# A change to a kernel

A Trainium2 kernel in raw Bass. Each change is traced through the code before it is run; then its result is given, and at the end why.

## The inputs

From the reference program:

~~~python
D_MODEL = 1024
BATCH = 1
SEQ = 256
DEPTH = 2
GRID_W = 64
CTX_LEN = 256
N_MIXERS = 2
N_HEADS = 16
N_KV_HEADS = 4
HEAD_DIM = 64
GROUP = N_HEADS // N_KV_HEADS
Q_WIDTH = N_HEADS * HEAD_DIM
KV_WIDTH = N_KV_HEADS * HEAD_DIM
WINDOW = 128
BLOCK = 128
SPAN = BLOCK + 2 * WINDOW
ROPE_BASE = 10000.0
AXIS_DIM = HEAD_DIM // 2
FOURIER_GROUPS = 4
FOURIER_GROUP_CH = D_MODEL // FOURIER_GROUPS
D_FF = 2816
N_MOD = 9
LN_EPS = 1e-5
ALPHA = (2.0 * DEPTH) ** 0.25
BETA = (8.0 * DEPTH) ** -0.25
NEG_INF = -1e30
N_ATTN_LAYERS = (DEPTH + N_MIXERS - 1) // N_MIXERS
N_FOURIER_LAYERS = (DEPTH + N_MIXERS - 2) // N_MIXERS
CHUNK = GRID_W
N_EVEN = (DEPTH + 1) // 2
N_ODD = DEPTH // 2
EPS = 1e-6
GDN_HEADS = 4
GDN_DK = 128
GDN_DV = 128
GDN_QK = GDN_HEADS * GDN_DK
GDN_V = GDN_HEADS * GDN_DV
SHORT_CONV = 3
GLA_HEADS = 4
GLA_DK = 64
GLA_DV = 128
GLA_QK = GLA_HEADS * GLA_DK
GLA_V = GLA_HEADS * GLA_DV
GLA_GATE_RANK = 16
GLA_GATE_TAU = 16.0
AB_WIDTH = sum(AB_SIZES)
HY_ORDER = 2
def setup_inputs(seed=0):
    out = dict(first_inputs(seed))
    for name, value in second_inputs(seed + 1).items():
        if name != "x":
            out[name + "_2"] = value
    return out
def setup_inputs(seed=0):
    import zlib
    import numpy as np
    out = dict(_drawn_inputs(seed))
    spreads = {}
    factors = {'mod_b': 3.771,
     'attn_bqkv': 8.0,
     'attn_sink': 8.0,
     'c_ctx_2': 3.108,
     'norm1_w_2': 7.355,
     'norm2_w_2': 7.185,
     'gdn_norm_w_2': 8.0,
     'gla_gate_b_2': 8.0,
     'gla_norm_w_2': 8.0,
     'hy_pos_b1_2': 8.0,
     'hy_pos_b2_2': 8.0,
     'hy_pos_b3_2': 7.248,
     'hy_freq_2': 8.0,
     'final_norm_w_2': 2.817}
    for name, (base, spread) in spreads.items():
        noise = np.random.default_rng([zlib.crc32(name.encode()), seed]).standard_normal(out[name].shape)
        drawn = base * np.exp(spread * noise) if base else spread * noise
        out[name] = jnp.asarray(drawn.astype(out[name].dtype))
    for name, factor in factors.items():
        out[name] = (out[name] * factor).astype(out[name].dtype)
    return out
~~~

## The kernel

This version passes the check below. Parts that the changes do not touch are left out, as marked.

~~~python
import math
import numpy as np
import concourse.bass as bass
from concourse import mybir
from contextlib import ExitStack, contextmanager
F32 = mybir.dt.float32
F32R = mybir.dt.float32r
U32 = mybir.dt.uint32
ALU = mybir.AluOpType
ACT = mybir.ActivationFunctionType
AX = mybir.AxisListType
P = 128
D = 1024
DT = D // P
T = 256
TT = T // P
# ... lines 17 to 22 left out
LN_EPS, RMS_EPS = 1e-5, 1e-6
ALPHA = 4.0 ** 0.25
NEG = -1e30
CK = 64
class Counter:
    def __init__(self, sem):
        self.sem, self.base, self.pending = sem, 0, 0
    def advance(self, n):
        self.base += n
class Steps:
    def __init__(self, eng, counter):
        self.eng, self.counter, self.n = eng, counter, 0
# ... lines 35 to 38 left out
    def end(self):
        self.counter.pending += self.n
class Core:
    def __init__(self, nc, ctx, weights, plan):
        self.nc, self.ctx, self.weights = nc, ctx, weights
        self.counters = {}
        self.plan = plan
        self.at = 0
# ... lines 47 to 53 left out
        self.ps = [ctx.enter_context(nc.psum_tensor(f"bank{b}", [P, 512], F32)) for b in range(8)]
    def sb(self, name, shape, dt=F32):
        return self.ctx.enter_context(self.nc.sbuf_tensor(name, shape, dt))
    def counter(self, name):
        if name not in self.counters:
            self.counters[name] = Counter(self.ctx.enter_context(self.nc.semaphore(name)))
        return self.counters[name]
    @contextmanager
    def block(self):
        with self.nc.Block() as block:
            yield block
        for s in self.counters.values():
            s.base, s.pending = s.base + s.pending, 0
    def acc(self, j):
        return self.ps[j // 2][:, (j % 2) * T:(j % 2) * T + T]
    def load(self, sp, i, slot):
        if self.last_in[slot] is not None:
            sp.wait_ge(self.used.sem, self.last_in[slot] + 1)
        sp.dma_start(self.wbuf[:, slot, :], self.weights[i, :, :]).then_inc(self.loaded[slot].sem, 16)
        self.last_in[slot] = i
        self.loads[slot] += 1
# ... lines 75 to 108 left out
def ffn(core, h, f, m=0):
    nc, used = core.nc, core.used
    wsplit, hs, hids, sg, tmp, side = f["wsplit"], f["hs"], f["hids"], f["sg"], f["tmp"], f["side"]
# ... lines 112 to 123 left out
    with core.block() as block:
        @block.sync
        def _(sp):
            core.load_ahead(sp)
# ... lines 128 to 170 left out
        def _(act):
            for k in range(DT):
                nc.scalar.copy(hs[:, 0, k, :], h[:, k, :]).then_inc(h_hi.sem, 1)
            def hi(c, place, r=0, first=False):
# ... lines 175 to 177 left out
                nc.scalar.copy(wsplit[:, c % S, 0, :], raw).then_inc(split_hi.sem, 1)
# ... lines 179 to 199 left out
        def _(dve):
# ... lines 201 to 204 left out
            def lo(c, place, r=0):
# ... lines 206 to 209 left out
            def gate(p, par, t, freed=None):
# ... lines 211 to 217 left out
                nc.vector.tensor_copy(hids[:, par, t, 0, :], tmp[:, t, :]).then_inc(hid_hi.sem, 1)
# ... lines 219 to 243 left out
            with dve.Fori(0, rounds) as r:
                for q in range(6):
# ... lines 246 to 248 left out
                    lo(8 + q, place_dve(q), r)
# ... lines 250 to 252 left out
            lo(32, rounds * body + place_dve(0))
            gate(PAIRS - 1, 0, 1, mbase + 3 * (PAIRS - 1) - 1)
            modulation_products(10 * m, rounds * body + place_dve(0) + 1)
    split_hi.advance(3 * PAIRS), multiplied.advance(3 * PAIRS)
    h_hi.advance(DT), h_split.advance(DT)
    for x in (silu_ready, gated, hid_hi, hid_ready):
# ... lines 259 to 290 stand in the diff
            last = core.nc.tensor.matmul(out, w[:, k * 2 * P + j * P:k * 2 * P + j * P + P], h[:, k, :],
                                         start=(k == 0), stop=(k == DT - 1))
    return last
def linear(core, h, name="linear"):
    nc, used = core.nc, core.used
    with core.block() as block:
        @block.sync
        def _(sp):
            core.load_ahead(sp)
        @block.tensor
        def _(pe):
            for c in range(4):
                w = core.chunk(pe, c)
                linear_tiles(core, pe, w, h, [core.acc(2 * c), core.acc(2 * c + 1)]).then_inc(used.sem, 1)
    core.stage_done()
def modulation(core, cpad, bias, mod, first, nch, partial):
    nc, used = core.nc, core.used
    parts_ready, turned = core.counter("mod_partial_copied"), core.counter("mod_turned")
    finished = core.counter("mod_finished")
    with core.block() as block:
        @block.sync
        def _(sp):
            core.load_ahead(sp)
        @block.tensor
        def _(pe):
            def turn(n):
# ... lines 317 to 321 left out
                last.then_inc(turned.sem, 1)
            for n in range(nch):
# ... lines 324 to 326 left out
                for k in range(DT):
                    g = k % 4
                    last = nc.tensor.matmul(core.ps[4 + n % 2][32 * g:32 * g + 32, 0:2 * P], cpad[:, k, :],
                                            w[:, k * 2 * P:(k + 1) * 2 * P], start=(k < 4), stop=(k >= 4),
                                            tile_position=(0, 32 * g))
# ... lines 332 to 336 left out
        def _(act):
            for n in range(nch):
                act.wait_ge(used.sem, used.base + n + 1)
                if n >= 2:
                    act.wait_ge(turned.sem, turned.base + n - 1)
                nc.scalar.copy(partial[:, n % 2, :], core.ps[4 + n % 2][:, 0:2 * P]).then_inc(parts_ready.sem, 1)
        @block.vector
        def _(dve):
            dve.wait_ge(turned.sem, turned.base + nch)
            at = slice(2 * first, 2 * (first + nch))
            nc.vector.tensor_tensor(mod[:, at, :], core.ps[7][:, 0:4 * nch].rearrange("p (m i) -> p m i", i=2),
                                    bias[:, at].unsqueeze(2).broadcast_to([P, 2 * nch, 2]),
                                    ALU.add).then_inc(finished.sem, 1)
    parts_ready.advance(nch), turned.advance(nch), finished.advance(1)
    core.stage_done()
def layer_norm(core, x, gate, g, b, y_modulation, h, diff, sq, rstd):
# ... lines 353 to 357 left out
    with core.block() as block:
        @block.tensor
        def _(pe):
            for j in range(DT):
                pe.wait_ge(mixed.sem, mixed.base + j + 1)
                last = nc.tensor.matmul(mean, core.ones_mean[:, :], x[:, j, :], start=(j == 0), stop=(j == DT - 1))
            last.then_inc(mean_done.sem, 1)
            for j in range(DT):
                pe.wait_ge(sq_done.sem, sq_done.base + j + 1)
                last = nc.tensor.matmul(var, core.ones_mean[:, :], sq[:, j, :], start=(j == 0), stop=(j == DT - 1))
            last.then_inc(var_done.sem, 1)
        def modulate(dve, j):
            scale, shift = y_modulation
            dve.wait_ge(x_done.sem, x_done.base + j + 1)
            nc.vector.tensor_scalar(h[:, j, :], x[:, j, :], scale[:, j:j + 1], shift[:, j:j + 1],
                                    ALU.mult, ALU.add).then_inc(h_done.sem, 1)
        @block.vector
        def _(dve):
            for j in range(DT):
                nc.vector.scalar_tensor_tensor(x[:, j, :], core.acc(j), gate[:, j:j + 1], x[:, j, :],
                                               ALU.mult, ALU.add).then_inc(mixed.sem, 1)
# ... lines 379 to 382 left out
            nc.vector.reciprocal(rstd[:, :], rstd[:, :]).then_inc(rstd_done.sem, 1)
# ... lines 384 to 391 left out
        def _(act):
# ... lines 393 to 396 left out
            nc.scalar.activation(rstd[:, :], var, ACT.Sqrt, bias=core.ln_eps).then_inc(rstd_done.sem, 1)
            for j in range(DT):
                act.wait_ge(unit_done.sem, unit_done.base + j + 1)
                nc.scalar.activation(x[:, j, :], diff[:, j, :], ACT.Identity, scale=g[:, j:j + 1],
                                     bias=b[:, j:j + 1]).then_inc(x_done.sem, 1)
# ... lines 402 to 405 left out
def rms_norm(core, x, gate, scale, shift, h, sq, rstd):
# ... lines 407 to 410 left out
    with core.block() as block:
        @block.tensor
        def _(pe):
            for j in range(DT):
                pe.wait_ge(sq_done.sem, sq_done.base + j + 1)
                last = nc.tensor.matmul(ms, core.ones_mean[:, :], sq[:, j, :], start=(j == 0), stop=(j == DT - 1))
            last.then_inc(var_done.sem, 1)
        @block.vector
        def _(dve):
            if gate is not None:
                for j in range(DT):
                    nc.vector.scalar_tensor_tensor(x[:, j, :], core.acc(j), gate[:, j:j + 1], x[:, j, :],
                                                   ALU.mult, ALU.add).then_inc(mixed.sem, 1)
            dve.wait_ge(rstd_done.sem, rstd_done.base + 1)
            nc.vector.reciprocal(rstd[:, :], rstd[:, :]).then_inc(rstd_done.sem, 1)
# ... lines 426 to 429 left out
        def _(act):
# ... lines 431 to 435 left out
            nc.scalar.activation(rstd[:, :], ms, ACT.Sqrt, bias=core.rms_eps).then_inc(rstd_done.sem, 1)
            for j in range(DT):
                act.wait_ge(unit_done.sem, unit_done.base + j + 1)
                nc.scalar.activation(h[:, j, :], sq[:, j, :], ACT.Identity, scale=scale[:, j:j + 1],
                                     bias=0.0 if shift is None else shift[:, j:j + 1]).then_inc(h_done.sem, 1)
# ... lines 441 to 444 left out
def attention(core, h, hc, out, a):
    nc, used = core.nc, core.used
    q, kk, v, tmp = a["q"], a["k"], a["v"], a["tmp"]
    bq, bk = core.col("bq"), core.col("bk")
    projected, biased = core.counter("attn_projected"), core.counter("attn_biased")
    turned, roped = core.counter("attn_rotated"), core.counter("attn_roped")
    with core.block() as block:
        @block.sync
        def _(sp):
            core.load_ahead(sp)
# ... lines 455 to 471 left out
        def _(dve):
# ... lines 473 to 478 left out
            for s in range(2):
                for t in range(2):
                    nc.vector.tensor_scalar(kk[:, s, t, :], core.ps[4 + s][:, t * T:t * T + T], bk[:, t:t + 1],
                                            None, ALU.add).then_inc(biased.sem, 1)
            dve.wait_ge(used.sem, used.base + 6)
            for s in range(2):
                for t in range(TT):
                    nc.vector.tensor_tensor(v[:, s, t, :], core.ps[6 + s][:, t * T:t * T + T], a["bv"][:, :],
                                            ALU.add).then_inc(biased.sem, 1)
    core.stage_done()
    biased.advance(DT + 8)
    with core.block() as block:
        pairs = [q[:, 2 * t:2 * t + 2, :] for t in range(DT // 2)] + [kk[:, 0, :, :]]
        flat = lambda x: x.rearrange("p a t -> p (a t)")
        @block.tensor
        def _(pe):
            for n, x in enumerate(pairs):
                nc.tensor.matmul(core.ps[n][:, :], a["swap"][:, :], flat(x), start=True, stop=True)\
                    .then_inc(turned.sem, 1)
        @block.vector
        def _(dve):
            step = Steps(dve, roped)
            both = lambda x: x.unsqueeze(1).broadcast_to([P, 2, T])
            for n, x in enumerate(pairs):
                dve.wait_ge(turned.sem, turned.base + n + 1)
                step(nc.vector.tensor_tensor(tmp[:, :, :], core.ps[n][:, :].rearrange("p (a t) -> p a t", a=2),
                                             both(a["sin"]), ALU.mult))
                step(nc.vector.tensor_tensor(x, x, both(a["cos"]), ALU.mult))
                step(nc.vector.tensor_tensor(x, x, tmp[:, :, :], ALU.add))
            step.end()
    turned.advance(len(pairs))
    scores_ready, masked, max_ready = core.counter("attn_scores"), core.counter("attn_masked"), core.counter("attn_max")
    exp_done, p_ready, p_turned = core.counter("attn_exp"), core.counter("attn_p_ready"), core.counter("attn_p_turned")
    pt_ready, pv_done, o_copied = core.counter("attn_pt_ready"), core.counter("attn_pv_done"), core.counter("attn_o_copied")
    dsteps = core.counter("attn_dve_steps")
# ... lines 514 to 544 stand in the diff
                for c in range(4):
                    last = nc.tensor.matmul(core.ps[4 + t % 2][64 * e:64 * e + 64, b * P:b * P + P],
# ... lines 547 to 552 stand in the diff
            def top(u):
# ... lines 554 to 577 stand in the diff
        def _(act):
            def copy_out(t):
                act.wait_ge(pv_done.sem, pv_done.base + 4 * t + 4)
                nc.scalar.copy(out[:, t, :], core.ps[4 + t % 2][:, 0:T]).then_inc(o_copied.sem, 1)
            def turn_back(u):
                act.wait_ge(p_turned.sem, p_turned.base + u + 1)
                if u >= 2:
                    act.wait_ge(pv_done.sem, pv_done.base + u - 1)
                nc.scalar.copy(pt[:, u % 2, :], core.ps[2 + u % 2][:, :]).then_inc(pt_ready.sem, 1)
            for u in range(N):
# ... lines 588 to 597 stand in the diff
                        copy_out((u - 1) // 4 - 1)
            turn_back(N - 1)
            copy_out(DT - 2), copy_out(DT - 1)
    for s in (scores_ready, masked, max_ready, exp_done, p_ready, p_turned, pt_ready, pv_done):
        s.advance(N)
    o_copied.advance(DT)
def fourier(core, h, out, cs, uv):
# ... lines 605 to 607 left out
    G = D // 256
# ... lines 609 to 639 left out
        def _(act):
            for n in range(2 * G):
                g, t = n // 2, n % 2
                act.wait_ge(uv_ready.sem, uv_ready.base + n + 1)
                if g >= 2:
                    act.wait_ge(f_ready.sem, f_ready.base + g - 1)
                nc.scalar.copy(uv[:, g % 2, t, :, :].rearrange("p a n -> p (a n)"), core.ps[2 * (g % 2) + t][:, :])\
                    .then_inc(uv_copied.sem, 1)
        @block.vector
        def _(dve):
            for g in range(G):
                dve.wait_ge(f_ready.sem, f_ready.base + g + 1)
                nc.vector.tensor_copy(out[:, 2 * g:2 * g + 2, :].rearrange("p m t -> p (m t)"),
                                      core.ps[4 + g % 2][:, :]).then_inc(f_copied.sem, 1)
    uv_ready.advance(2 * G), uv_copied.advance(2 * G), f_ready.advance(G), f_copied.advance(G)
NG = 4
TK = 2 * TT
def ab_project(core, h, hc, b):
    nc, used = core.nc, core.used
    raw, qkv = b["raw"], b["qkv"]
    copied, conv, small, convd = (core.counter(n) for n in ("ab_copied", "ab_conv_steps", "ab_small_ready", "ab_conv_done"))
    padded, smalls = core.counter("ab_padded"), core.counter("ab_small_copied")
    with core.block() as block:
        @block.sync
        def _(sp):
            core.load_ahead(sp)
        @block.tensor
        def _(pe):
            def free(n):
                if n >= 8:
                    pe.wait_ge(copied.sem, copied.base + n - 7)
            n = 0
            for c in range(14):
                w = core.chunk(pe, c)
                if c in (10, 11):
                    for src in (hc, h):
# ... lines 676 to 680 left out
                        last.then_inc(used.sem if src is h else small.sem, 1)
                        n += 1
                else:
                    for src in ((hc, h) if c in (0, 1, 2, 3, 9) else (h,)):
                        free(n)
                        last = linear_tiles(core, pe, w, src, [core.ps[n % 8][:, 0:T], core.ps[n % 8][:, T:2 * T]])
                        last.then_inc(used.sem if src is h else small.sem, 1)
# ... lines 688 to 709 left out
        def _(act):
            for n, (c, src, nctx) in enumerate(order):
# ... lines 712 to 717 left out
                nc.scalar.copy(destination(c, src), core.ps[n % 8][:, :].rearrange("p (a t) -> p a t", a=2))\
                    .then_inc(copied.sem, 1)
# ... lines 720 to 723 left out
        def _(dve):
# ... lines 725 to 730 left out
            for i in range(20):
                c, src = (i // 2, 0) if i < 8 else ((4 + (i - 8) // 2, 1) if i < 12 else ((i - 12) // 2, 1))
                tile = i + 4 if i < 8 else i - 8
                dve.wait_ge(copied.sem, copied.base + n_of[(c, src)] + 1)
# ... lines 735 to 829 left out
        def _(act):
            for n, i in enumerate(tiles):
                nc.scalar.activation(b["sq12"][:, n, :], qkv[:, i, :], ACT.Square).then_inc(sq_d.sem, 1)
            for n, i in enumerate(tiles):
                act.wait_ge(sum_d.sem, sum_d.base + n // 2 + 1)
                query = 8 <= i < 12
                nc.scalar.activation(b["sq12"][:, n, :], core.ps[n // 2][:, (n % 2) * T:(n % 2) * T + T], ACT.Sqrt,
                                     scale=float(P) if query else 1.0, bias=core.q_eps if query else core.rms_eps)\
                    .then_inc(norm_d.sem, 1)
        @block.tensor
        def _(pe):
            for n in range(12):
                pe.wait_ge(sq_d.sem, sq_d.base + n + 1)
                last = nc.tensor.matmul(core.ps[n // 2][:, (n % 2) * T:(n % 2) * T + T], core.ones[:, :],
                                        b["sq12"][:, n, :], start=True, stop=True)
                if n % 2:
                    last.then_inc(sum_d.sem, 1)
        @block.vector
        def _(dve):
            step = Steps(dve, scaled)
            for n, i in enumerate(tiles):
                dve.wait_ge(norm_d.sem, norm_d.base + n + 1)
                step(nc.vector.reciprocal(b["sq12"][:, n, :], b["sq12"][:, n, :]))
                step(nc.vector.tensor_tensor(qkv[:, i, :], qkv[:, i, :], b["sq12"][:, n, :], ALU.mult))
            step.end()
    sq_d.advance(12), sum_d.advance(6), norm_d.advance(12)
def turn_tiles(core, pairs):
    nc = core.nc
    ready, copied = core.counter("tiles_turned"), core.counter("tiles_copied")
    with core.block() as block:
        @block.tensor
        def _(pe):
            for n, (ins, out) in enumerate(pairs):
                if n >= 4:
                    pe.wait_ge(copied.sem, copied.base + n - 3)
                for c, x in enumerate(ins):
                    last = nc.tensor.transpose(core.ps[n % 4][:, c * P:c * P + P], x, core.ident[:, :])
                last.then_inc(ready.sem, 1)
        @block.scalar
        def _(act):
            for n, (ins, out) in enumerate(pairs):
                act.wait_ge(ready.sem, ready.base + n + 1)
                nc.scalar.copy(out, core.ps[n % 4][:, :]).then_inc(copied.sem, 1)
# ... lines 873 to 881 left out
        def _(act):
            step = Steps(act, a_s)
            step(nc.scalar.activation(b["bg"][:, :, :], gc[:, 0, :, :], ACT.Exp))
            act.wait_ge(d_s.sem, d_s.base + 2)
            step(nc.scalar.activation(b["ed"][:, :, :], b["ed"][:, :, :], ACT.Exp))
            step.end()
        @block.vector
        def _(dve):
            step = Steps(dve, d_s)
            step(nc.vector.tensor_scalar(b["ngc"][:, :, :], gc[:, 0, :, :], -1.0, None, ALU.mult))
            step(nc.vector.tensor_tensor(b["ed"][:, :, :], gc[:, 1, :, :], gc[:, 0, :, :], ALU.subtract))
            dve.wait_ge(a_s.sem, a_s.base + 1)
            step(nc.vector.tensor_tensor(b["bg"][:, :, :], b["bg"][:, :, :], b["beta"][:, :, :], ALU.mult))
            step.end()
def gdn_tile(core, b, n):
    nc = core.nc
    g, beta, gc, rows, qkv = b["g"], b["beta"], b["gc"], b["rows"], b["qkv"]
# ... lines 899 to 905 left out
    jobs = [("l", d) for d in range(2)] + ([("a", d) for d in range(2)] if latent else [])
    with core.block() as block:
# ... lines 908 to 921 left out
        def _(act):
# ... lines 923 to 934 left out
            for m, (kind, d) in enumerate(jobs):
                act.wait_ge(ex_s.sem, ex_s.base + m + 1)
                src = gc[:, 0, :, :] if kind == "l" else b["ngc"][:, :, :]
                for h in range(NG):
                    last = nc.scalar.activation(b["dd"][:, m % 2, h, :], b["dd"][:, m % 2, h, :], ACT.Exp,
                                                bias=src[:, n, 4 * d + h:4 * d + h + 1])
                last.then_inc(dd_s.sem, 1)
        @block.vector
        def _(dve):
            def exponent(m):
# ... lines 945 to 949 left out
                mask = b["masks"][:, d, 0 if kind == "l" else 1, :].unsqueeze(1).broadcast_to([P, NG, P])
                nc.vector.tensor_tensor(b["dd"][:, m % 2, :, :], mask, rows[:, 4 * d:4 * d + 4, :],
                                        ALU.subtract if kind == "l" else ALU.add).then_inc(ex_s.sem, 1)
# ... lines 953 to 981 left out
def gdn_solve(core, b, tile):
# ... lines 983 to 986 left out
    sg = [{k: core.counter(f"{k}_{d}") for k in names} for d in range(2)]
    own = [core.counter(f"gdn_solve_dve_{d}") for d in range(2)]
    hs = [slice(i * P, i * P + P) for i in range(NG)]
    with core.block() as block:
# ... lines 991 to 1056 left out
        def _(dve):
            steps = [Steps(dve, own[d]) for d in range(2)]
            def mask(n, lv, d, out):
# ... lines 1060 to 1092 left out
def gdn_scan(core, b):
# ... lines 1094 to 1102 left out
    with core.block() as block:
        @block.tensor
        def _(pe):
            pe.wait_ge(z_s.sem, z_s.base + 1)
            for i in range(8):
                for d in range(2):
                    n, half = chunk_tile(order[d][i])
                    lo = CK * half
# ... lines 1111 to 1117 left out
                for d in range(2):
                    n, half = chunk_tile(order[d][i])
                    lo = CK * half
# ... lines 1121 to 1145 left out
        def _(dve):
            nc.vector.memset(s[:, :, :], 0.0).then_inc(z_s.sem, 1)
            dve.wait_ge(z_s.sem, z_s.base + 1)
            for i in range(8):
                for d in range(2):
                    n, half = chunk_tile(order[d][i])
                    lo = CK * half
# ... lines 1153 to 1155 left out
                    nc.vector.tensor_tensor(u[lo:lo + CK, d, :],
                                            b["u0"][lo:lo + CK, n, 4 * d:4 * d + 4, :].rearrange("p h t -> p (h t)"),
                                            core.ps[d][lo:lo + CK, :], ALU.subtract).then_inc(u_s[d].sem, 1)
# ... lines 1159 to 1176 left out
def gla_prepare(core, b):
# ... lines 1178 to 1182 left out
    with core.block() as block:
        @block.vector
        def _(dve):
# ... lines 1186 to 1192 left out
            for i in range(4):
                d, t = i // 2, i % 2
                end, mid = (CK - 1, CK // 2) if d == 0 else (0, CK // 2 - 1)
# ... lines 1196 to 1214 left out
        def _(act):
            step = Steps(act, a_s)
            act.wait_ge(d_s.sem, d_s.base + 4)
            for i in range(4):
                end = CK - 1 if i // 2 == 0 else 0
# ... lines 1220 to 1231 left out
        def _(pe):
            for i in range(4):
                for n in range(2):
                    for e in range(2):
                        last = nc.tensor.matmul(core.ps[2 * i + e][:, n * P:n * P + P],
                                                b["kr"][64 * e:64 * e + 64, i, n * P:n * P + P],
                                                b["qr"][64 * e:64 * e + 64, i, n * P:n * P + P], start=True, stop=True)
                last.then_inc(p_s.sem, 1)
# ... lines 1240 to 1250 left out
def gla_scan(core, b):
# ... lines 1252 to 1260 left out
    with core.block() as block:
        @block.tensor
        def _(pe):
# ... lines 1264 to 1273 left out
            for i in range(8):
                for d in range(2):
                    n, half = chunk_tile(order[d][i])
                    lo = CK * half
# ... lines 1278 to 1304 left out
def ab_merge(core, src, z, gain, sq):
    nc = core.nc
    squared, summed = core.counter("merge_squared"), core.counter("merge_sums")
    act_done, steps = core.counter("merge_act_done"), core.counter("merge_dve_steps")
    with core.block() as block:
        @block.scalar
        def _(act):
# ... lines 1312 to 1315 left out
            for h in range(NG):
                act.wait_ge(summed.sem, summed.base + h // 2 + 1)
                nc.scalar.activation(sq[:, h, :], core.ps[h // 2][:, (h % 2) * T:(h % 2) * T + T], ACT.Sqrt,
                                     scale=1.0 / P, bias=core.rms_eps).then_inc(act_done.sem, 1)
        @block.tensor
        def _(pe):
            for h in range(NG):
                pe.wait_ge(squared.sem, squared.base + h + 1)
                last = nc.tensor.matmul(core.ps[h // 2][:, (h % 2) * T:(h % 2) * T + T], core.ones[:, :], sq[:, h, :],
                                        start=True, stop=True)
                if h % 2:
                    last.then_inc(summed.sem, 1)
# ... lines 1328 to 1338 left out
def hyena_project(core, h, b):
    nc, used = core.nc, core.used
    raw, u = b["raw"], b["u"]
    copied, padded, steps = core.counter("hy_copied"), core.counter("hy_padded"), core.counter("hy_conv_steps")
    with core.block() as block:
        @block.sync
        def _(sp):
            core.load_ahead(sp)
        @block.tensor
        def _(pe):
            for c in range(12):
                w = core.chunk(pe, c)
                if c >= 8:
                    pe.wait_ge(copied.sem, copied.base + c - 7)
                linear_tiles(core, pe, w, h, [core.ps[c % 8][:, 0:T], core.ps[c % 8][:, T:2 * T]])\
                    .then_inc(used.sem, 1)
        @block.scalar
        def _(act):
            act.wait_ge(padded.sem, padded.base + 1)
            for c in range(12):
                act.wait_ge(used.sem, used.base + c + 1)
                nc.scalar.copy(raw[:, 2 * c:2 * c + 2, 1:T + 1], core.ps[c % 8][:, :].rearrange("p (a t) -> p a t", a=2))\
                    .then_inc(copied.sem, 1)
        @block.vector
        def _(dve):
# ... lines 1364 to 1368 left out
            for i in range(24):
                dve.wait_ge(copied.sem, copied.base + i // 2 + 1)
# ... lines 1371 to 1387 left out
        def _(pe):
            for i in range(3):
                lhs, rhs = ((b["hy_w1"], Z), (b["hy_w2"], hid), (b["hy_w3"], hid))[i]
                if i:
                    pe.wait_ge(a_s.sem, a_s.base + i)
                nc.tensor.matmul(core.ps[0][0:64, 0:T], lhs[:, :], rhs[:, :], start=True, stop=True).then_inc(p_s.sem, 1)
# ... lines 1394 to 1408 left out
        def _(act):
            for i in range(3):
                act.wait_ge(d_s.sem, d_s.base + 6 * (i + 1))
                nc.scalar.activation(hid[:, :], t1[:, :], ACT.Sin).then_inc(a_s.sem, 1)
    p_s.advance(3), a_s.advance(3)
def hyena_conv(core, b, n, z, gate, skip):
# ... lines 1415 to 1418 left out
    with core.block() as block:
        jobs = [(t, half) for t in range(TT) for half in range(2)]
        @block.tensor
        def _(pe):
            for m, (t, half) in enumerate(jobs):
                for dr in range(2):
                    at = (dr * 2 + n) * D + half * 512
                    last = nc.tensor.matmul(core.ps[2 * m + dr][:, :], b["hidden"][:, t * P:t * P + P],
                                            b["hy_filt"][:, at:at + 512], start=True, stop=True)
                last.then_inc(f_s.sem, 1)
# ... lines 1429 to 1447 left out
    with core.block() as block:
# ... lines 1449 to 1486 left out
        def _(act):
            m = 0
            for half in range(2):
                sl = slice(half * 512, half * 512 + 512)
                for f in range(2):
                    for ri in range(2):
                        act.wait_ge(kr_s.sem, kr_s.base + m + 1)
                        nc.scalar.copy(ks[:, f, ri, sl], core.ps[m % 4][:, :]).then_inc(kc_s.sem, 1)
                        m += 1
# ... lines 1496 to 1526 left out
COL_AT, NCOL = {}, 0
# ... lines 1528 to 1530 left out
def load(core, pairs, first=False):
    done = core.counter("inputs_loaded")
    with core.block() as block:
        @block.sync
        def _(sp):
            for dst, src in pairs:
                sp.dma_start(dst, src).then_inc(done.sem, 16)
            if first:
                core.load_first(sp, 0, 0)
            sp.wait_ge(done.sem, done.base + 16 * len(pairs))
    done.advance(16 * len(pairs))
SIDE = {0: (2, [(0, c) for c in range(20, 36)] + [(1, c) for c in range(6)]),
# ... lines 1543 to 1548 left out
def program(nc, a, out, until=99):
    with ExitStack() as ctx:
        core = Core(nc, ctx, a["weights"], PLAN)
        x = core.sb("x", [P, DT, T])
        cols = core.sb("cols", [P, NCOL])
        core.col = lambda name: cols[:, COL_AT[name][0]:COL_AT[name][0] + COL_AT[name][1]]
        mods = [core.sb(f"mod_{i}", [P, 72 if i < 2 else 48, 2]) for i in range(4)]
# ... lines 1556 to 1562 stand in the diff
        cpads = core.sb("silu_c", [P, 2, DT, 32])
        top = [0]
        space = {}
        @contextmanager
        def phase(name, size, splits):
            with ExitStack() as scope:
                get = lambda n, shape, dt: scope.enter_context(nc.sbuf_tensor(f"{name}_{n}", shape, dt))
                space["arena"], space["size"] = get("arena", [P, size], F32), size
                if splits:
                    space["splits"] = dict(wsplit=get("weights_split", [P, 3, 2, CH], F32R),
                                           hs=get("h_split", [P, 2, DT, T], F32R),
                                           hids=get("hidden_split", [P, 2, 2, 2, T], F32R))
                top[0] = 0
                yield
        def carve(*shape, parts=P):
            n = int(np.prod(shape))
            v = space["arena"][0:parts, top[0]:top[0] + n]
            top[0] += n
            assert top[0] <= space["size"], top[0]
# ... lines 1582 to 1587 left out
            return v
        def emit(v):
            done = core.counter("output_stored")
            with core.block() as block:
                @block.sync
# ... lines 1593 to 1600 stand in the diff
            with core.block() as block:
                @block.vector
                def _(dve):
                    nc.vector.memset(cpads[:, :, :, :], 0.0).then_inc(ready.sem, 1)
                @block.scalar
                def _(act):
                    act.wait_ge(ready.sem, ready.base + 1)
                    for i, name in enumerate(("c", "c_ctx", "c_2", "c_ctx_2")):
                        nc.scalar.activation(cpads[:, i // 2, :, i % 2], core.col(name), ACT.Silu).then_inc(ready.sem, 1)
            ready.advance(5)
        def vec(i, j, s=0):
            return mods[i][:, j * DT:(j + 1) * DT, s]
# ... lines 1613 to 1615 left out
                def _(dve):
                    step = Steps(dve, dsteps)
                    for o, i, op, other in ops:
                        if isinstance(other, float):
                            step(nc.vector.tensor_scalar(o, i, other, None, op))
                        else:
                            step(nc.vector.tensor_tensor(o, i, other, op))
                    step.end()
        D8 = lambda k: der[:, k * DT:(k + 1) * DT]
        def modulate(src, dst, scale, shift):
            m = core.counter("modulated")
            with core.block() as block:
                @block.vector
                def _(dve):
                    for j in range(DT):
                        nc.vector.tensor_scalar(dst[:, j, :], src[:, j, :], scale[:, j:j + 1], shift[:, j:j + 1],
                                                ALU.mult, ALU.add).then_inc(m.sem, 1)
            m.advance(DT)
        ln = lambda i, j: (core.col("ln_g")[:, (3 * i + j) * DT:(3 * i + j + 1) * DT],
                           core.col("ln_b")[:, (3 * i + j) * DT:(3 * i + j + 1) * DT])
        def modulation_of(i, first, n, base):
            top[0] = base
            partial = carve(2, 2 * P)
            modulation(core, cpads[:, i // 2, :, :], core.col(f"mod_b{i}"), mods[i], first, n, partial)
        def feed_forward(h, base, stage=None):
            top[0] = base
            f = dict(space["splits"], sg=carve(2, 2, T), tmp=carve(2, T), side=None)
            m, jobs = SIDE.get(stage, (0, []))
            if m:
                f["silu"] = cpads[:, jobs[0][0] // 2, :, 0]
                start = top[0]
                f["side"] = carve(PAIRS * m, 2 * P)
# ... lines 1648 to 1654 stand in the diff
                ops = {0: (D8(0), vec(i, 1, s), ALU.add, 1.0), 1: (D8(1), vec(i, 4, s), ALU.add, 1.0),
                       3: (D8(3), vec(i, 2, s), ALU.mult, 0.5 / ALPHA), 4: (D8(4), vec(i, 5, s), ALU.mult, 1.0 / ALPHA)}
                if 2 in which:
                    ops |= {2: (D8(2), vec(i, 7, s), ALU.add, 1.0), 5: (D8(5), vec(i, 8, s), ALU.mult, 0.5 / ALPHA)}
# ... lines 1659 to 1668 stand in the diff
            layer_norm(core, cx, D8(3), *ln(0, 0), (D8(1), vec(0, 3, 1)), hc, diff, sq, rstd)
            derive(scales(0, 0, range(6)))
            modulate(x, h, D8(0), vec(0, 0))
            diff, sq, rstd = feed_forward(h, base, 1)
            layer_norm(core, x, D8(3), *ln(0, 0), (D8(1), vec(0, 3)), h, diff, sq, rstd)
# ... lines 1674 to 1681 stand in the diff
                        (at["swap"], a["swap"]), (at["bv"], a["bv"]), (at["sink"], a["sink"])])
            attention(core, h, hc, o, at)
            modulation_of(2, 0, 8, base)
            linear(core, o)
            top[0] = base
            layer_norm(core, x, D8(4), *ln(0, 1), (D8(2), vec(0, 6)), h, carve(DT, T), carve(DT, T), carve(T))
            diff, sq, rstd = feed_forward(h, base, 2)
            derive([(D8(6), vec(1, 1), ALU.add, 1.0)])
# ... lines 1690 to 1695 left out
            top[0] = base
            cs, uv, fo = carve(2, 3, T), carve(2, TT, 2, T), carve(DT, T)
            load(core, [(cs, a["dft"])])
            fourier(core, h, fo, cs, uv)
            modulation_of(1, 28, 8, base)
            derive(scales(1, 0, (2, 5)))
            linear(core, fo)
            top[0] = base
# ... lines 1704 to 1710 stand in the diff
        def gains(i, s):
            ops = []
            for m, scale, norm in ((0, 1, "norm1"), (1, 4, "norm2"))[:2 - s]:
                n = core.col(norm)[:, (i - 2) * DT:(i - 1) * DT]
                ops += [(D8(m), vec(i, scale, s), ALU.add, 1.0), (D8(m), D8(m), ALU.mult, n)]
            return ops
        def recurrent_mixer():
            h = carve(DT, T)
            hc = carve(DT, T)
            base = top[0]
            cx = carve(DT, T)
            load(core, [(cx, a["ctx_2"])])
# ... lines 1723 to 1744 left out
                def _(dve):
                    nc.vector.memset(b["w_gate"], 0.0).then_inc(cleared.sem, 1)
# ... lines 1747 to 1849 left out
def layout(i):
# ... lines 1851 to 1856 left out
    at = np.concatenate([[0], np.cumsum(sizes)])
# ... lines 1858 to 1862 left out
    mod = [_chunks(m) for m in (*i["mod_w"], *i["mod_w_2"])]
    def with_side(ffn, stage):
        m, jobs = SIDE[stage]
# ... lines 1866 to 1880 left out
    mlp = np.zeros((P, 4), f32)
    for k, n in enumerate(("hy_pos_b1_2", "hy_pos_b2_2", "hy_pos_b3_2", "hy_freq_2")):
        mlp[:64, k] = i[n][0]
    cols = {"c": i["c"], "c_ctx": i["c_ctx"], "c_2": i["c_2"], "c_ctx_2": i["c_ctx_2"], "mod_b0": i["mod_b"][0],
            "mod_b1": i["mod_b"][1], "mod_b2": i["mod_b_2"][0], "mod_b3": i["mod_b_2"][1], "ln_g": i["ln_g"],
            "ln_b": i["ln_b"], "norm1": i["norm1_w_2"], "norm2": i["norm2_w_2"], "final": i["final_norm_w_2"],
            "bq": bqkv[:1024][perm], "bk": bqkv[1024:1280], "ab_conv": i["ab_conv_w_2"][0],
            "gdn_norm_w": i["gdn_norm_w_2"], "gla_norm_w": i["gla_norm_w_2"], "gla_gate_b": i["gla_gate_b_2"][0],
            "hy_conv": i["hy_conv_w_2"][0], "hy_skip": i["hy_skip_2"][0]}
    a["cols"] = np.concatenate([mlp if n == "hy_mlp" else _features(cols[n]) for n, _ in COLS], 1)
    assert a["cols"].shape == (P, NCOL)
# ... lines 1892 to 1899 stand in the diff
    qpos, kpos = np.arange(T)[:, None], np.arange(T)[None, :]
    mask = np.zeros((T, 2 * T), f32)
    mask[:, :T] = np.where(np.abs(qpos - kpos) <= 128, 0, NEG)
    a["mask"] = _tiles(mask)
    inv = 10000.0 ** (-np.arange(0, 32, 2) / 32)
    pos = np.arange(T)
    ang = np.concatenate([(pos // 64)[:, None] * inv, (pos % 64)[:, None] * inv], -1)
    rope = np.zeros((P, 2, T), f32)
    swap = np.zeros((P, P), f32)
# ... lines 1909 to 1930 left out
        block = (r // (2 * s) == c // (2 * s)) & (r // s != c // s)
# ... lines 1932 to 1965 left out
~~~

## The check

Each version is built for the chip and then run in the instruction-level simulator with its race detector on. The run must end, and the outputs must be finite and agree with the reference within bounds. A version can fail by a data race, a semaphore race, a deadlock, NaN or inf, wrong values, a read of memory that it has not written, or a refusal by the build. The simulator fills memory that was never written with NaN and refuses most reads of bytes that still belong to an earlier tile.

## Change 1, to the kernel above

~~~diff
--- before.py
+++ after.py
@@ -259,32 +259,44 @@
         x.advance(2 * PAIRS)
     side_steps.advance(PAIRS * m * (DT - 1))
     core.stage_done()
-def side_columns(core, side, jobs):
+def side_columns(core, side, jobs, rows):
     nc = core.nc
-    summed, added = core.counter("side_summed"), core.counter("side_added")
-    with core.block() as block:
-        @block.tensor
-        def _(pe):
-            for n in range(len(jobs)):
-                for t in range(2):
-                    last = nc.tensor.matmul(core.ps[7][:, 2 * n + t:2 * n + t + 1], side[:, n, t * P:t * P + P],
-                                            core.ones[:, 0:1], start=True, stop=True)
+    summed, copied = core.counter("side_summed"), core.counter("side_rows_copied")
+    turned, added = core.counter("side_turned"), core.counter("side_added")
+    G = -(-len(jobs) // 4)
+    with core.block() as block:
+        @block.tensor
+        def _(pe):
+            for r in range(G):
+                for g in range(4):
+                    n = min(G * g + r, len(jobs) - 1)
+                    last = nc.tensor.matmul(core.ps[7][32 * g:32 * g + 32, 0:2 * P], core.unit_row(r), side[:, n, :],
+                                            start=(r == 0), stop=(r == G - 1), tile_position=(0, 32 * g))
             last.then_inc(summed.sem, 1)
-        @block.vector
-        def _(dve):
-            dve.wait_ge(summed.sem, summed.base + 1)
+            pe.wait_ge(copied.sem, copied.base + 1)
+            for t in range(2):
+                last = nc.tensor.transpose(core.ps[6][:, t * P:t * P + P], rows[:, t * P:t * P + P], core.ident[:, :])
+            last.then_inc(turned.sem, 1)
+        @block.scalar
+        def _(act):
+            act.wait_ge(summed.sem, summed.base + 1)
+            nc.scalar.copy(rows, core.ps[7][:, 0:2 * P]).then_inc(copied.sem, 1)
+        @block.vector
+        def _(dve):
+            dve.wait_ge(turned.sem, turned.base + 1)
             n = 0
             while n < len(jobs):
                 mod, bias, tile = jobs[n]
                 end = n
-                while end < len(jobs) and jobs[end][0] is mod and jobs[end][2] == tile + 2 * (end - n):
+                while end < min(len(jobs), G * (n // G + 1)) and jobs[end][0] is mod and jobs[end][2] == tile + 2 * (end - n):
                     end += 1
-                w = 2 * (end - n)
-                nc.vector.tensor_tensor(mod[:, tile:tile + w, 0], core.ps[7][:, 2 * n:2 * n + w],
-                                        bias[:, tile:tile + w], ALU.add).then_inc(added.sem, 1)
+                w, at = end - n, 32 * (n // G) + n % G
+                pairs = lambda v: v[:, tile:tile + 2 * w].rearrange("p (n t) -> p n t", t=2)
+                nc.vector.tensor_tensor(pairs(mod[:, :, 0]), core.ps[6][:, 0:2 * P].rearrange("p (t c) -> p c t", t=2)
+                                        [:, at:at + w, :], pairs(bias), ALU.add).then_inc(added.sem, 1)
                 added.pending += 1
                 n = end
-    summed.advance(1)
+    summed.advance(1), copied.advance(1), turned.advance(1)
 def linear_tiles(core, pe, w, h, outs):
     for j, out in enumerate(outs):
         for k in range(DT):
@@ -514,31 +526,22 @@
     sm, pt, st = a["sm"], a["pt"], a["stat"]
     units = [(t, e, b) for t in range(DT) for e in range(2) for b in range(TT)]
     N = len(units)
+    SCORES = (0, 1, 6)
     with core.block() as block:
         @block.tensor
         def _(pe):
             def scores(u):
                 t, e, b = units[u]
                 lo = 64 * e
-                if u >= 2:
-                    pe.wait_ge(masked.sem, masked.base + u - 1)
+                if u >= 3:
+                    pe.wait_ge(masked.sem, masked.base + u - 2)
                 for s in range(2):
-                    last = nc.tensor.matmul(core.ps[u % 2][:, s * T:s * T + T], q[lo:lo + 64, t, b * P:b * P + P],
+                    last = nc.tensor.matmul(core.ps[SCORES[u % 3]][:, s * T:s * T + T], q[lo:lo + 64, t, b * P:b * P + P],
                                             kk[lo:lo + 64, s, t // 4, :], start=True, stop=True)
                 last.then_inc(scores_ready.sem, 1)
-            scores(0), scores(1)
-            for u in range(N):
+            def values(u):
                 t, e, b = units[u]
                 head = 2 * (t // 4) + e
-                pe.wait_ge(p_ready.sem, p_ready.base + u + 1)
-                if u >= 2:
-                    pe.wait_ge(pt_ready.sem, pt_ready.base + u - 1)
-                for c in range(4):
-                    last = nc.tensor.transpose(core.ps[2 + u % 2][:, c * P:c * P + P], sm[:, u % 2, c * P:c * P + P],
-                                               core.ident[:, :])
-                last.then_inc(p_turned.sem, 1)
-                if u + 2 < N:
-                    scores(u + 2)
                 pe.wait_ge(pt_ready.sem, pt_ready.base + u + 1)
                 if u % 4 == 0 and t >= 2:
                     pe.wait_ge(o_copied.sem, o_copied.base + t - 1)
@@ -547,6 +550,20 @@
                                             v[:, c // 2, c % 2, head * HD:head * HD + HD],
                                             pt[:, u % 2, c * P:c * P + P], start=(c == 0), stop=(c == 3))
                 last.then_inc(pv_done.sem, 1)
+            scores(0), scores(1), scores(2)
+            for u in range(N):
+                pe.wait_ge(p_ready.sem, p_ready.base + u + 1)
+                if u >= 2:
+                    pe.wait_ge(pt_ready.sem, pt_ready.base + u - 1)
+                for c in range(4):
+                    last = nc.tensor.transpose(core.ps[2 + u % 2][:, c * P:c * P + P], sm[:, u % 3, c * P:c * P + P],
+                                               core.ident[:, :])
+                last.then_inc(p_turned.sem, 1)
+                if u + 3 < N:
+                    scores(u + 3)
+                if u >= 1:
+                    values(u - 1)
+            values(N - 1)
         @block.vector
         def _(dve):
             step = Steps(dve, dsteps)
@@ -554,24 +571,24 @@
                 t, e, b = units[u]
                 head = 8 * (t // 4) + 4 * e + t % 4
                 dve.wait_ge(scores_ready.sem, scores_ready.base + u + 1)
-                if u >= 2:
-                    dve.wait_ge(p_turned.sem, p_turned.base + u - 1)
-                nc.vector.tensor_tensor(sm[:, u % 2, :], core.ps[u % 2][:, :], a["mask"][:, b, :], ALU.add)\
+                if u >= 3:
+                    dve.wait_ge(p_turned.sem, p_turned.base + u - 2)
+                nc.vector.tensor_tensor(sm[:, u % 3, :], core.ps[SCORES[u % 3]][:, :], a["mask"][:, b, :], ALU.add)\
                     .then_inc(masked.sem, 1)
                 dve.wait_ge(masked.sem, masked.base + u + 1)
-                step(nc.vector.tensor_reduce(st[:, u % 2, 0:1], sm[:, u % 2, :], AX.X, ALU.max))
-                nc.vector.tensor_scalar(st[:, u % 2, 1:2], st[:, u % 2, 0:1], a["sink"][:, head:head + 1], -1.0,
+                step(nc.vector.tensor_reduce(st[:, u % 3, 0:1], sm[:, u % 3, :], AX.X, ALU.max))
+                nc.vector.tensor_scalar(st[:, u % 3, 1:2], st[:, u % 3, 0:1], a["sink"][:, head:head + 1], -1.0,
                                         ALU.max, ALU.mult).then_inc(max_ready.sem, 1)
             def normalize(u):
                 dve.wait_ge(exp_done.sem, exp_done.base + u + 1)
-                step(nc.vector.tensor_tensor(st[:, u % 2, 4:5], st[:, u % 2, 2:3], st[:, u % 2, 3:4], ALU.add))
-                step(nc.vector.reciprocal(st[:, u % 2, 5:6], st[:, u % 2, 4:5]))
-                nc.vector.tensor_scalar(sm[:, u % 2, :], sm[:, u % 2, :], st[:, u % 2, 5:6], None, ALU.mult)\
+                step(nc.vector.tensor_tensor(st[:, u % 3, 4:5], st[:, u % 3, 2:3], st[:, u % 3, 3:4], ALU.add))
+                step(nc.vector.reciprocal(st[:, u % 3, 5:6], st[:, u % 3, 4:5]))
+                nc.vector.tensor_scalar(sm[:, u % 3, :], sm[:, u % 3, :], st[:, u % 3, 5:6], None, ALU.mult)\
                     .then_inc(p_ready.sem, 1)
-            top(0)
+            top(0), top(1)
             for u in range(N):
-                if u + 1 < N:
-                    top(u + 1)
+                if u + 2 < N:
+                    top(u + 2)
                 normalize(u)
             step.end()
         @block.scalar
@@ -588,10 +605,10 @@
                 t, e, b = units[u]
                 head = 8 * (t // 4) + 4 * e + t % 4
                 act.wait_ge(max_ready.sem, max_ready.base + u + 1)
-                nc.scalar.activation(sm[:, u % 2, :], sm[:, u % 2, :], ACT.Exp, bias=st[:, u % 2, 1:2],
-                                     accum_out=st[:, u % 2, 2:3])
-                nc.scalar.activation(st[:, u % 2, 3:4], a["sink"][:, head:head + 1], ACT.Exp,
-                                     bias=st[:, u % 2, 1:2]).then_inc(exp_done.sem, 1)
+                nc.scalar.activation(sm[:, u % 3, :], sm[:, u % 3, :], ACT.Exp, bias=st[:, u % 3, 1:2],
+                                     accum_out=st[:, u % 3, 2:3])
+                nc.scalar.activation(st[:, u % 3, 3:4], a["sink"][:, head:head + 1], ACT.Exp,
+                                     bias=st[:, u % 3, 1:2]).then_inc(exp_done.sem, 1)
                 if u >= 1:
                     turn_back(u - 1)
                     if (u - 1) % 4 == 3 and u >= 8:
@@ -1556,7 +1573,8 @@
         der = core.sb("derived", [P, 160])
         consts = core.sb("consts", [P, 3, P])
         core.ident, core.ones_mean, core.ones = (consts[:, i, :] for i in range(3))
-        selector = core.sb("selector", [P, 5])
+        selector = core.sb("selector", [P, 5 + 63])
+        core.unit_row = lambda r: selector[:, 5 + 31 - r:5 + 63 - r]
         core.selector = selector[:, 0:2]
         core.ln_eps, core.rms_eps, core.q_eps = (selector[:, i:i + 1] for i in (2, 3, 4))
         core.one = consts[:, 2, 0:1]
@@ -1593,8 +1611,6 @@
                 def _(sp):
                     sp.dma_start(out, v[:, :, :]).then_inc(done.sem, 16)
                     sp.wait_ge(done.sem, 16)
-        load(core, [(cols[:, :], a["cols"]), (selector[:, :], a["selector"]), (consts[:, :, :], a["consts"]),
-                    (x[:, :, :], a["x"])], first=True)
         ready = core.counter("cpad_ready")
         dsteps = core.counter("derived_steps")
         def prepare():
@@ -1648,7 +1664,7 @@
                 top[0] = start
             ffn(core, h, f, m)
             if m:
-                side_columns(core, f["side"], [(mods[i], core.col(f"mod_b{i}"), 2 * c) for i, c in jobs])
+                side_columns(core, f["side"], [(mods[i], core.col(f"mod_b{i}"), 2 * c) for i, c in jobs], f["sg"][:, 0, 0, :])
             return carve(DT, T), carve(DT, T), carve(T)
         def first_block():
             def scales(i, s, which):
@@ -1659,10 +1675,11 @@
                 return [ops[w] for w in which]
             h, hc = carve(DT, T), carve(DT, T)
             base = top[0]
+            cx = space["arena"][:, space["size"] - DT * T:].rearrange("p (j t) -> p j t", j=DT)
+            load(core, [(cols[:, :], a["cols"]), (selector[:, :], a["selector"]), (consts[:, :, :], a["consts"]),
+                        (cx, a["ctx"]), (x[:, :, :], a["x"])], first=True)
             prepare()
             modulation_of(0, 0, 20, base)
-            cx = space["arena"][:, space["size"] - DT * T:].rearrange("p (j t) -> p j t", j=DT)
-            load(core, [(cx, a["ctx"])])
             derive(scales(0, 1, (0, 1, 3)))
             modulate(cx, h, D8(0), vec(0, 0, 1))
             diff, sq, rstd = feed_forward(h, base, 0)
@@ -1674,8 +1691,8 @@
             if until == 1:
                 return emit(h)
             top[0] = base
-            at = dict(q=carve(DT, T), k=carve(2, 2, T), v=carve(2, TT, T), tmp=carve(2, T), sm=carve(2, 2 * T),
-                      pt=carve(2, 2 * T), stat=carve(2, 8), mask=carve(TT, 2 * T), cos=carve(T), sin=carve(T),
+            at = dict(q=carve(DT, T), k=carve(2, 2, T), v=carve(2, TT, T), tmp=carve(2, T), sm=carve(3, 2 * T),
+                      pt=carve(2, 2 * T), stat=carve(3, 8), mask=carve(TT, 2 * T), cos=carve(T), sin=carve(T),
                       swap=carve(P), bv=carve(T), sink=carve(NH))
             o = carve(DT, T)
             load(core, [(at["mask"], a["mask"]), (at["cos"], a["rope"][:, 0, :]), (at["sin"], a["rope"][:, 1, :]),
@@ -1704,7 +1721,7 @@
             layer_norm(core, x, D8(4), *ln(1, 1), (D8(2), vec(1, 6)), h, carve(DT, T), carve(DT, T), carve(T))
             diff, sq, rstd = feed_forward(h, base)
             layer_norm(core, x, D8(5), *ln(1, 2), None, h, diff, sq, rstd)
-        with phase("first", 14800, True):
+        with phase("first", 15272, True):
             first_block()
             if until <= 4:
                 return None if until < 4 else emit(x)
@@ -1892,8 +1909,9 @@
     for n, src in (("x", i["x"][0]), ("ctx", i["ctx"][0]), ("ctx_2", i["ctx_2"][0])):
         a[n] = _tiles(src.T)
     a["consts"] = np.ascontiguousarray(np.stack([np.eye(P), np.full((P, P), 1 / D), np.ones((P, P))], 1).astype(f32))
-    sel = np.zeros((P, 5), f32)
-    sel[:, 2:] = LN_EPS / ALPHA ** 2, RMS_EPS, P * RMS_EPS
+    sel = np.zeros((P, 5 + 63), f32)
+    sel[:, 5 + 31] = 1
+    sel[:, 2:5] = LN_EPS / ALPHA ** 2, RMS_EPS, P * RMS_EPS
     for g in range(4):
         sel[32 * g, 0] = sel[32 * g + 1, 1] = 1
     a["selector"] = sel
~~~

### Trace

1. Hunks in order.
 - `side_columns`: new argument `rows`; sums go by `unit_row(r)` into ps[7], an ACT copy, two transposes into ps[6], then a DVE bias add. New semaphores are `side_rows_copied` and `side_turned`.
 - Attention PE: score banks become `SCORES = (0, 1, 6)`, with `values` delayed one unit.
 - Attention DVE and ACT: `sm` and `st` use three slots; `top` runs two ahead.
 - `selector` is 68 wide; `unit_row` is defined.
 - The first `load` moves into `first_block` and gains `cx`.
 - `feed_forward` passes `sg[:, 0, 0, :]` as rows.
 - `sm=carve(3, 2 * T)`, `stat=carve(3, 8)`; arena 15272.
 - The host `sel` array is 68 wide.

2. `core.unit_row = lambda r: selector[:, 5 + 31 - r:5 + 63 - r]` spans columns 36-r to 67-r, so 32 columns. The one column of ones is `sel[:, 5 + 31]`, column 36, which is index r of the slice. r=0 reads 36..67 and r=5 reads 31..62, both inside 68. Columns 2..4, set by `sel[:, 2:5]`, would enter only for r of 32 or more. Stage 0 has 16+6 = 22 jobs, so G = 6. The selector is loaded in full before use.

3. Are the sums accumulated correctly in ps[7]? For r=0 the four g matmuls have start set, each at partitions 32g..32g+31. The Trainium skill's PSUM page says a first matmul clears the has_written bits of its bank over the quadrants it writes, so the four groups do not clear each other. r=1..5 accumulate. Each matmul writes all 32 rows: row r gets the sum of side[n], the others add zero. Rows 6..31 hold zeros rather than unwritten bytes. For g=3, n runs 18,19,20,21,21,21; the duplicates land in rows 100 and 101, which no job reads. The form (128 x 32 stationary, `tile_position=(0, 32 * g)`, 256 columns) is that of `modulation`.

4. Chain in `side_columns`: the final matmul increments `summed`. The TensorE page states that matmuls start and end in program order, so one increment covers all 24. ACT waits for `summed.base + 1`, copies [128,256] into `rows`, and increments `copied`. PE waits `copied.base + 1`, transposes twice, and increments `turned` on the second. DVE waits `turned.base + 1`. ACT reads bank 7 after PE has finished it, while PE next writes bank 6. Bases move by `summed.advance(1), copied.advance(1), turned.advance(1)`; `added` goes through pending. No count is left over.

5. `rows` is sg's first 256 floats. Are they live? `ffn` ended its block, and `top[0] = start` lies after sg and tmp, so the later `diff` does not cover it. `side` lies after tmp too, so the ACT write does not hit the data being summed.

6. Column mapping. After the transposes, ps[6][p, t*128 + 32g + r] is feature t*128+p of job 6g+r. The view `"p (t c) -> p c t"` sliced at `32 * (n // G) + n % G` gives [P, w, 2]. Runs: n=0..5 at 0, w=6; n=6..11 at 32, w=6; n=12..15 at 64, w=4 (the module changes at 16); n=16,17 at 68, w=2; n=18..21 at 96, w=4. The `G * (n // G + 1)` bound stops a run at a quadrant. Output tile+2i+t matches `pairs`. DVE has one PSUM input and one SBUF input, both from partition 0; legal.

7. Attention scores. scores(0..2) fill banks 0, 1, 6. scores(3) waits masked >= 1, i.e. unit 0's read of bank 0 is over. scores(31) waits masked >= 29, unit 28, and 28%3 = 31%3 = 1. Bank 6 was last read by the v bias in an earlier block, and nothing else printed in this block names it. Banks 2..5 stay with transposes and values.

8. `sm` slots. top(3) waits p_turned >= 1: unit 0's transposes have read slot 0. top(31) waits p_turned >= 29, unit 28. ACT's exponent in slot u%3 waits max_ready, after the mask write and the reduction. normalize waits exp_done. The PE read `sm[:, u % 3` follows p_ready. All three engines use the same modulus.

9. `st` slots. Could top(3) overwrite a bias that ACT still reads? DVE order is top(0), top(1), top(2), normalize(0), top(3). normalize(0) waited exp_done >= 1, which is on ACT's second activation, after the first on a strict FIFO queue. Columns 2 and 3 of unit 0 were read by a `step` before max_ready of unit 3 and followed by further steps and waits. The body of `Steps.__call__` is left out; normalize's steps use it as before.

10. Delayed `values`. pt slot: turn_back(u) waits pv_done >= u-1, so values(u-2) has read that slot. values(u) waits pt_ready >= u+1. Bank 2+u%2: the transposes for u wait pt_ready >= u-1, so unit u-2 is copied. Output banks: values(8), t=2, waits o_copied >= 1, meaning bank 4's t=0 has been copied.

11. Is there a wait cycle? PE at u=5 needs p_ready 6, thus exp(5), which follows turn_back(3) on ACT. That needs p_turned 4 and pv_done 2, i.e. values(1), issued in PE trip 2. DVE before normalize(5) runs top(7), needing p_turned 5 and scores(7), both from PE trip 4. PE trip 5 then runs scores(8) (masked 6, done) and values(4) (pt_ready 5). ACT turn_back(4) follows exp(5) and needs pv_done 3, values(2), from trip 3. No circle.

12. ACT at u=8 runs copy_out(0), pv_done >= 4, issued in PE trip 4. PE's values(8) comes in trip 9 and needs that copy: satisfied. Tail: turn_back(31) needs pv_done 30, values(29), in trip 30. values(28) needs o_copied 6, given by copy_out(5) at ACT u=28. The final `values(N - 1)` brings pv_done to 32, and copy_out(7) passes. Totals of every advance stay N, and o_copied is 8.

13. Arena, in floats: base 4096 + q 2048 + k 1024 + v 1024 + tmp 512 + sm 1536 + pt 1024 + stat 24 + mask 1024 + cos 256 + sin 256 + swap 128 + bv 256 + sink 16 + o 2048 = 15272. The assertion admits equality. Growth is 472 x 4 = 1888 bytes, plus 252 for the selector. The weight buffer's lines and NCOL are left out, so the whole SBUF total cannot be formed.

14. Moved load. `prepare()` is the first reader of cols in this block, and it follows the load, which waits for 16*5. cx sits at 13224..15271. modulation's partial is at 4096..4607; stage 0's side ends at 4096+1536+22*256 = 11264. Neither reaches cx before its layer norm. x, consts and selector are likewise loaded ahead of all uses in `first_block`.

15. Weighing: no printed wait is short, no slot is reused early, and the column mapping holds. The riskiest new access is the third score bank with its `sm` slot, closed by `masked.base + u - 2` and `p_turned.base + u - 2`. What remains is the unseen SBUF total. The forecast is a pass.

Verdict before the run: it passes the check (chance of passing: 88 in 100).

### Result

The version passed the check.

## Why change 1 passed

A near version deadlocked:

~~~text
DeadlockException: Deadlock detected!
simulate(): machine quiescent with 54 timeline(s) still parked — deadlock:
  core 0 I-4116: parked on SemWait { wait: SyncWait { sync_type: semaphore, id: 144, ant_name: Some("attn_p_ready"), wait_mode: sem_ge_imm, wait_value: Some(1), wait_reg: None }, receive_overhead_ns: 29 }
  core 0 I-4576: parked on SemWait { wait: SyncWait { sync_type: semaphore, id: 140, ant_name: Some("attn_scores"), wait_mode: sem_ge_imm, wait_value: Some(3), wait_reg: None }, receive_overhead_ns: 7 }
~~~

From that version to this one:

~~~diff
--- before.py
+++ after.py
@@ -527,4 +527,5 @@
     units = [(t, e, b) for t in range(DT) for e in range(2) for b in range(TT)]
     N = len(units)
+    SCORES = (0, 1, 6)
     with core.block() as block:
         @block.tensor
@@ -533,8 +534,8 @@
                 t, e, b = units[u]
                 lo = 64 * e
-                if u >= 2:
-                    pe.wait_ge(masked.sem, masked.base + u - 1)
+                if u >= 3:
+                    pe.wait_ge(masked.sem, masked.base + u - 2)
                 for s in range(2):
-                    last = nc.tensor.matmul(core.ps[u % 2][:, s * T:s * T + T], q[lo:lo + 64, t, b * P:b * P + P],
+                    last = nc.tensor.matmul(core.ps[SCORES[u % 3]][:, s * T:s * T + T], q[lo:lo + 64, t, b * P:b * P + P],
                                             kk[lo:lo + 64, s, t // 4, :], start=True, stop=True)
                 last.then_inc(scores_ready.sem, 1)
@@ -550,5 +551,5 @@
                                             pt[:, u % 2, c * P:c * P + P], start=(c == 0), stop=(c == 3))
                 last.then_inc(pv_done.sem, 1)
-            scores(0), scores(1)
+            scores(0), scores(1), scores(2)
             for u in range(N):
                 pe.wait_ge(p_ready.sem, p_ready.base + u + 1)
@@ -559,6 +560,6 @@
                                                core.ident[:, :])
                 last.then_inc(p_turned.sem, 1)
-                if u + 2 < N:
-                    scores(u + 2)
+                if u + 3 < N:
+                    scores(u + 3)
                 if u >= 1:
                     values(u - 1)
@@ -573,5 +574,5 @@
                 if u >= 3:
                     dve.wait_ge(p_turned.sem, p_turned.base + u - 2)
-                nc.vector.tensor_tensor(sm[:, u % 3, :], core.ps[u % 2][:, :], a["mask"][:, b, :], ALU.add)\
+                nc.vector.tensor_tensor(sm[:, u % 3, :], core.ps[SCORES[u % 3]][:, :], a["mask"][:, b, :], ALU.add)\
                     .then_inc(masked.sem, 1)
                 dve.wait_ge(masked.sem, masked.base + u + 1)
~~~

The easiest place to break is start-up of the two-ahead `top`. Before `normalize(0)` raises `p_ready`, DVE runs `top(0), top(1)` and then `top(u + 2)` at u=0. `top(2)` waits `scores_ready.base + u + 1`, that is 3, while PE's first trip opens with a wait for `p_ready` 1. `scores(0), scores(1), scores(2)` puts the third increment ahead of that wait.

The near version primed only `scores(0), scores(1)` and issued `scores(u + 2)` after the wait. Its message shows both sides: I-4116 parked on `attn_p_ready` value 1 (PE), I-4576 on `attn_scores` value 3 (DVE). The two engines wait on each other, by the code's own order.

In later trips, `top(u+2)` needs `scores(u+2)`, issued in trip u-1 by `scores(u + 3)` after `p_ready` reaches u, which `normalize(u-1)` supplies before `top(u+2)` on DVE. The three scores issued ahead of the first wait get one bank each from `SCORES = (0, 1, 6)`, and `masked.base + u - 2` guards reuse. For u=3 that is masked 1, the read of bank 0 by unit 0. The deciding rule comes from the code: PE must lead by as many scores as DVE consumes before its first `p_ready`.

On a chip. No chip run of this version is shown, and a pass in the simulator leaves that open.

The trace in hindsight. Step 11 decided it: for u=5 it found that `top(7)` needs `scores(7)` from trip 4, the lead of three the near version lacked. It ran only that middle trip; the first, where the near version stopped, was never run as a cycle, though step 7 ("scores(0..2) fill banks 0, 1, 6") and step 9 (the order through `top(2)`, `normalize(0)`) hold its facts. Step 9 leaned on the left-out `Steps` body, and step 13 left the SBUF total open; the pass settles that the build fits, and that the simulator's detector raised nothing over the `st` slots.

To carry over. When a consumer is moved to run further ahead of the signal its producer waits for, run the first trip: the producer must issue, before its first wait on that signal, every item the consumer takes before giving it.
